# Earlier operand prefetch and engine rebalancing at the start of the FFN down projection

A Trainium2 kernel in Tile, reviewed for correctness before it was run.

## The reference

~~~python
import jax, jax.numpy as jnp
from jax import lax
import numpy as np
D_MODEL = 1024
BATCH = 1
SEQ = 1024
DEPTH = 2
N_MIXERS = 2
HG_HEADS = 8
HG_DK = D_MODEL // HG_HEADS
HG_DV = D_MODEL // HG_HEADS
HG_KDIM = HG_HEADS * HG_DK
HG_VDIM = HG_HEADS * HG_DV
HG_CHUNK = 64
N_HGRN = (DEPTH + 1) // 2
LRU_WIDTH = D_MODEL
LRU_BLOCKS = 4
LRU_BW = LRU_WIDTH // LRU_BLOCKS
CONV_WIDTH = 4
LRU_C = 8.0
N_LRU = DEPTH // 2
D_FF = ((8 * D_MODEL // 3 + 255) // 256) * 256
EPS = 1e-6
kernel_name = "hgrn2_rglru_interleaved_trunk"
def rmsnorm(x, w):
    xf = x.astype(jnp.float32)
    y = xf * lax.rsqrt(jnp.mean(xf * xf, axis=-1, keepdims=True) + EPS) * w.astype(jnp.float32)
    return y.astype(x.dtype)
def hgrn2_mixer(h, w_in, lb, norm_w, w_out):
    B, S, _ = h.shape
    C = HG_CHUNK
    nc = S // C
    proj = h @ w_in
    q, fl, v, g = jnp.split(proj, [HG_KDIM, 2 * HG_KDIM, 2 * HG_KDIM + HG_VDIM], axis=-1)
    q = jax.nn.silu(q.astype(jnp.float32))
    fl = fl.astype(jnp.float32)
    lbv = lb.astype(jnp.float32)
    log_f = jnp.logaddexp(jnp.log(lbv), jnp.log1p(-lbv) + jax.nn.log_sigmoid(fl))
    k = (1.0 - lbv) * jax.nn.sigmoid(-fl)
    def to_chunks(t, d):
        return t.reshape(B, nc, C, HG_HEADS, d).transpose(1, 0, 3, 2, 4)
    qc = to_chunks(q, HG_DK)
    kc = to_chunks(k, HG_DK)
    vc = to_chunks(v.astype(jnp.float32), HG_DV)
    bc = jnp.cumsum(to_chunks(log_f, HG_DK), axis=3)
    causal = jnp.tril(jnp.ones((C, C), dtype=bool))[:, :, None]
    def step(state, inp):
        qb, kb, vb, bb = inp
        rel = bb[:, :, :, None, :] - bb[:, :, None, :, :]
        decay = jnp.exp(jnp.where(causal, rel, -jnp.inf))
        scores = jnp.einsum('bhtk,bhtsk,bhsk->bhts', qb, decay, kb)
        o = jnp.einsum('bhts,bhsv->bhtv', scores, vb) + jnp.einsum('bhtk,bhkv->bhtv', qb * jnp.exp(bb), state)
        b_last = bb[:, :, -1, :]
        state = jnp.exp(b_last)[..., None] * state + jnp.einsum(
            'bhsk,bhsv->bhkv', kb * jnp.exp(b_last[:, :, None, :] - bb), vb)
        return state, o
    s0 = jnp.zeros((B, HG_HEADS, HG_DK, HG_DV), jnp.float32)
    _, oc = lax.scan(step, s0, (qc, kc, vc, bc))
    o = oc.transpose(1, 0, 3, 2, 4).reshape(B, S, HG_HEADS, HG_DV)
    o = o * lax.rsqrt(jnp.mean(o * o, axis=-1, keepdims=True) + EPS) * norm_w.astype(jnp.float32)
    o = o.reshape(B, S, HG_VDIM) * jax.nn.silu(g.astype(jnp.float32))
    return o.astype(h.dtype) @ w_out
def rglru_mixer(h, w_in, conv_w, conv_b, wa, ba, wx, bx, lam, w_out):
    B, S, _ = h.shape
    proj = h @ w_in
    y, u = jnp.split(proj, [LRU_WIDTH], axis=-1)
    y = jax.nn.gelu(y.astype(jnp.float32))
    u = u.astype(jnp.float32)
    u_pad = jnp.pad(u, ((0, 0), (CONV_WIDTH - 1, 0), (0, 0)))
    cw = conv_w.astype(jnp.float32)
    uc = conv_b.astype(jnp.float32)
    for tap in range(CONV_WIDTH):
        uc = uc + u_pad[:, tap:tap + S, :] * cw[tap]
    ub = uc.reshape(B, S, LRU_BLOCKS, LRU_BW)
    r = jax.nn.sigmoid(jnp.einsum('bsnc,ncd->bsnd', ub, wa.astype(jnp.float32)).reshape(B, S, LRU_WIDTH)
                       + ba.astype(jnp.float32))
    ig = jax.nn.sigmoid(jnp.einsum('bsnc,ncd->bsnd', ub, wx.astype(jnp.float32)).reshape(B, S, LRU_WIDTH)
                        + bx.astype(jnp.float32))
    log_a = -LRU_C * r * jax.nn.softplus(-lam.astype(jnp.float32))
    a = jnp.exp(log_a)
    b_in = jnp.sqrt(-jnp.expm1(2.0 * log_a)) * (ig * uc)
    def combine(left, right):
        a1, b1 = left
        a2, b2 = right
        return a1 * a2, a2 * b1 + b2
    _, hs = lax.associative_scan(combine, (a, b_in), axis=1)
    return (hs * y).astype(h.dtype) @ w_out
def swiglu(h, w_in, w_out):
    gate, up = jnp.split(h @ w_in, [D_FF], axis=-1)
    return (jax.nn.silu(gate) * up) @ w_out
def setup_inputs(seed: int = 0) -> dict:
    key = jax.random.key(seed)
    ks = jax.random.split(key, 24)
    f32 = jnp.float32
    D = D_MODEL
    def nrm(k, shape, fan_in):
        return jax.random.normal(k, shape, f32) * (fan_in ** -0.5)
    x = jax.random.normal(ks[0], (BATCH, SEQ, D), f32)
    norm_mix = 1.0 + 0.02 * jax.random.normal(ks[1], (DEPTH, D), f32)
    norm_ffn = 1.0 + 0.02 * jax.random.normal(ks[2], (DEPTH, D), f32)
    norm_final = 1.0 + 0.02 * jax.random.normal(ks[3], (D,), f32)
    hgrn_w_in = nrm(ks[4], (N_HGRN, D, 2 * HG_KDIM + 2 * HG_VDIM), D)
    hgrn_lb = 0.1 * jax.random.normal(ks[5], (N_HGRN + 1, HG_KDIM), f32)
    hgrn_norm = 1.0 + 0.02 * jax.random.normal(ks[6], (N_HGRN, HG_DV), f32)
    hgrn_w_out = nrm(ks[7], (N_HGRN, HG_VDIM, D), HG_VDIM)
    lru_w_in = nrm(ks[8], (N_LRU, D, 2 * LRU_WIDTH), D)
    lru_conv_w = nrm(ks[9], (N_LRU, CONV_WIDTH, LRU_WIDTH), CONV_WIDTH)
    lru_conv_b = 0.01 * jax.random.normal(ks[10], (N_LRU, LRU_WIDTH), f32)
    lru_wa = nrm(ks[11], (N_LRU, LRU_BLOCKS, LRU_BW, LRU_BW), LRU_BW)
    lru_ba = 0.01 * jax.random.normal(ks[12], (N_LRU, LRU_WIDTH), f32)
    lru_wx = nrm(ks[13], (N_LRU, LRU_BLOCKS, LRU_BW, LRU_BW), LRU_BW)
    lru_bx = 0.01 * jax.random.normal(ks[14], (N_LRU, LRU_WIDTH), f32)
    a0 = jax.random.uniform(ks[15], (N_LRU, LRU_WIDTH), f32, 0.9, 0.999)
    s = a0 ** (1.0 / LRU_C)
    lru_lambda = jnp.log(s) - jnp.log1p(-s)
    lru_w_out = nrm(ks[16], (N_LRU, LRU_WIDTH, D), LRU_WIDTH)
    ffn_w_in = nrm(ks[17], (DEPTH, D, 2 * D_FF), D)
    ffn_w_out = nrm(ks[18], (DEPTH, D_FF, D), D_FF)
    return {"x": x, "norm_mix": norm_mix, "norm_ffn": norm_ffn, "norm_final": norm_final,
            "hgrn_w_in": hgrn_w_in, "hgrn_lb": hgrn_lb, "hgrn_norm": hgrn_norm, "hgrn_w_out": hgrn_w_out,
            "lru_w_in": lru_w_in, "lru_conv_w": lru_conv_w, "lru_conv_b": lru_conv_b,
            "lru_wa": lru_wa, "lru_ba": lru_ba, "lru_wx": lru_wx, "lru_bx": lru_bx,
            "lru_lambda": lru_lambda, "lru_w_out": lru_w_out,
            "ffn_w_in": ffn_w_in, "ffn_w_out": ffn_w_out}
def reference(x, norm_mix, norm_ffn, norm_final, hgrn_w_in, hgrn_lb, hgrn_norm, hgrn_w_out,
              lru_w_in, lru_conv_w, lru_conv_b, lru_wa, lru_ba, lru_wx, lru_bx, lru_lambda, lru_w_out,
              ffn_w_in, ffn_w_out):
    lb_all = jnp.cumsum(jax.nn.softmax(hgrn_lb.astype(jnp.float32), axis=0), axis=0)
    for l in range(DEPTH):
        j = l // N_MIXERS
        hn = rmsnorm(x, norm_mix[l])
        if l % N_MIXERS == 0:
            mix = hgrn2_mixer(hn, hgrn_w_in[j], lb_all[j], hgrn_norm[j], hgrn_w_out[j])
        else:
            mix = rglru_mixer(hn, lru_w_in[j], lru_conv_w[j], lru_conv_b[j], lru_wa[j], lru_ba[j],
                              lru_wx[j], lru_bx[j], lru_lambda[j], lru_w_out[j])
        x = x + mix
        x = x + swiglu(rmsnorm(x, norm_ffn[l]), ffn_w_in[l], ffn_w_out[l])
    return rmsnorm(x, norm_final)
_drawn_inputs = setup_inputs
def setup_inputs(seed=0):
    import zlib
    import numpy as np
    out = dict(_drawn_inputs(seed))
    spreads = {}
    factors = {'norm_ffn': 2.933,
     'norm_final': 27.164,
     'hgrn_lb': 6.736,
     'hgrn_norm': 4.136,
     'lru_ba': 200.0,
     'lru_bx': 64.0,
     'lru_conv_b': 8.0,
     'lru_wa': 3.044}
    for name, (base, spread) in spreads.items():
        noise = np.random.default_rng([zlib.crc32(name.encode()), seed]).standard_normal(out[name].shape)
        drawn = base * np.exp(spread * noise) if base else spread * noise
        out[name] = __import__('jax').numpy.asarray(drawn.astype(out[name].dtype))
    for name, factor in factors.items():
        out[name] = (out[name] * factor).astype(out[name].dtype)
    return out
~~~

## The kernel before

This version passed the check below.

Parts that the change does not touch are left out, as marked.

~~~python
import math
from contextlib import ExitStack
import concourse.bass as bass
import concourse.tile as tile
from concourse import mybir
from concourse.masks import make_identity
from concourse._compat import with_exitstack
F32 = mybir.dt.float32
F32R = mybir.dt.float32r
I32 = mybir.dt.int32
U8 = mybir.dt.uint8
AF = mybir.ActivationFunctionType
ALU = mybir.AluOpType
P = 128
H = 512
EPS = 1e-6
GELU_C = 0.7978845608028654
N_ST, N_OUT = 7000.0, 1500.0
BLO = "010"
DELAY = {
    "n10": (7000.0, 3000.0),
    "n11": (6400.0, 2500.0),
# ... lines 23 to 27 left out
TAILS = (1, 3)
GRP = 4
LASTO = ((0, 0), None, (1, 0), None, (0, 1), (1, 1))
G_PL = 5500.0
LATE = 1
LASTC = 2
N_F, N_G = 2000.0, 2000.0
XC = 8, 0
Q1, Q2, Q3, Q4 = 4000.0, 600.0, 9000.0, 4
W_AT = (4, 6)
AHEAD = 3
NBT = 1
BT = ("F", "slab")
WL = "01000"
G_LV, G_PK, G_PU, G_PO, LAG = 1300.0, 1000.0, 1500.0, 5500.0, 1000.0
# ... lines 43 to 66 left out
):
    nc = tc.nc
    _, S, D = x.shape
    KT = D // P
    NHALF = S // H
    CPH = H // P
    DFF = ffn_w_out.shape[1]
    NH = hgrn_w_in.shape[2] // (4 * P)
    NB = lru_wa.shape[1]
    cp = ctx.enter_context(tc.tile_pool(name="const", bufs=1))
    sp = ctx.enter_context(tc.tile_pool(name="work", bufs=2))
    ps = ctx.enter_context(tc.tile_pool(name="psum", bufs=8, space=bass.MemoryType.PSUM))
    dp = ctx.enter_context(tc.tile_pool(name="spill", bufs=1, space=bass.MemoryType.DRAM))
# ... lines 80 to 93 left out
    BUFS = {"slab": 57, "x": 16, "raw": 6, "whi": 6, "wlo": 6, "F": 1}
    def t2k(tag, name, dtype=F32):
        return sp.tile([P, H], dtype, tag=tag, name=name, bufs=BUFS.get(tag, 2))
    def slab(name, dtype=F32):
        return t2k("slab", name, dtype)
    def psb(name):
        return ps.tile([P, H], F32, tag="p", name=name, bufs=8)
    def pe(ins):
        return keep(ins)
    ident = cp.tile([P, P], F32, name="ident")
    make_identity(nc, ident[:])
    ones = cp.tile([P, P], F32, name="ones")
    nc.vector.memset(ones[:], 1.0)
    identi = cp.tile([P, P], U8, name="identi")
    nc.vector.tensor_copy(identi[:], ident[:])
    masks = {}
    def make_mask(m):
        mf = t2k("D", f"mf{m}")[:, :P]
        keep(nc.gpsimd.memset(mf, 0.0))
        v = mf.rearrange("p (b h m) -> p b h m", h=2, m=m)[:, :, 1, :]
        keep(nc.gpsimd.memset(v, 1.0))
        nb = P // (2 * m)
        keep(
            nc.gpsimd.affine_select(
                out=v, in_=v, pattern=[[-2 * m, nb], [0, m]], compare_op=ALU.is_ge, fill=0.0, base=0, channel_multiplier=1
            )
        )
        keep(
            nc.gpsimd.affine_select(
                out=v, in_=v, pattern=[[2 * m, nb], [0, m]], compare_op=ALU.is_ge, fill=0.0, base=m - 1, channel_multiplier=-1
            )
        )
        mi = cp.tile([P, P], U8, name=f"mask{m}")
        keep(nc.gpsimd.tensor_copy(mi[:], mf))
        masks[m] = mi
    xT = {}
    xd = {(d, half): dp.tile([P, H], F32, name=f"xd{d}_{half}") for half in range(NHALF) for d in range(KT)}
# ... lines 131 to 152 left out
    def square_x(half, d):
        sq = t2k("A" if d else "u", f"sqx{half}_{d}")
        act(sq[:], xr[half, d][:], AF.Square)
        if d:
            keep(nc.gpsimd.tensor_tensor(sq0[half][:], sq0[half][:], sq[:], ALU.add))
        else:
            sq0[half] = sq
    def factors_x(half):
        st = sp.tile([P, CPH], F32, tag="st0", name=f"st0_{half}")
        sq = sq0[half][:].rearrange("p (c f) -> p c f", f=P)
        keep(nc.vector.tensor_reduce(st[:], sq, mybir.AxisListType.X, ALU.add))
        rs = cp.tile([P, CPH], F32, name=f"rsx{half}")
# ... lines 165 to 179 left out
    def load(name, src):
        raw = t2k("raw", f"raw_{name}")
        w = raw[:]
        if len(src.shape) == 3:
            w = w.rearrange("p (k f) -> p k f", k=src.shape[1])
        dma(w, src)
        return raw[:]
    def w_cols(name, w, c0, tag="w", lo_engine=None):
        src = w[:, c0 : c0 + P].rearrange("(k p) f -> p k f", p=P)
        raws = [load(f"{name}_{j}", src[:, 4 * j : 4 * j + 4, :]) for j in range(KT // 4)]
        res = []
        for j, raw in enumerate(raws):
            hi, lo = split(f"{name}_{j}", raw, tag, lo_engine)
            res += [(hi[:, k * P : (k + 1) * P], lo[:, k * P : (k + 1) * P]) for k in range(4)]
        return res
    def w_row(name, w, r, lo_engine=None, tag="w"):
        raws = [load(f"{name}_{j}", w[r : r + P, j * H : (j + 1) * H]) for j in range(D // H)]
        res = []
        for j, raw in enumerate(raws):
            hi, lo = split(f"{name}_{j}", raw, tag, lo_engine)
            res += [(hi[:, k * P : (k + 1) * P], lo[:, k * P : (k + 1) * P]) for k in range(4)]
        return res
# ... lines 202 to 220 left out
    def finish(c):
        while c in jobs:
            step(c)
    def gemm(pt, ops, first=True, last=True, skip=False, ns=648):
        n = len(ops)
        for i, ((wh, wl), (xh, xl)) in enumerate(ops):
            st = (first and i == 0, last and i == n - 1)
            pe(mm(pt, wh, xh, start=st[0], stop=False, skip_group_check=skip))
            pe(mm(pt, wh, xl, start=False, stop=False, skip_group_check=skip))
            pe(mm(pt, wl, xh, start=False, stop=st[1], skip_group_check=skip))
            tick(ns)
    def rsqrt(name, src, scale, n):
        m = sp.tile([P, n], F32, tag="rs_m", name=f"rm_{name}")
        ts(m[:], src, scale, EPS, ALU.mult, ALU.add)
        yi = sp.tile([P, n], I32, tag="rs_i", name=f"ri_{name}")
        ts(yi[:], m[:].bitcast(I32), -0.5, 1597463007.0, ALU.mult, ALU.add)
        y = yi[:].bitcast(F32)
        for it in range(3):
            a = sp.tile([P, n], F32, tag="rs_a", name=f"ra_{name}_{it}")
            yn = sp.tile([P, n], F32, tag="rs_y", name=f"ry_{name}_{it}")
# ... lines 241 to 257 left out
    def row_scale(name, rs, n_bc):
        dg = sp.tile([P, CPH, P], F32, tag="slab", name=f"dg_{name}", bufs=BUFS["slab"])
# ... lines 260 to 271 left out
    def norm_half(name, wname, wi, half):
# ... lines 273 to 276 left out
        for d in range(KT):
            h = slab(f"hf_{nm}_{d}")
            stt(h[:], half_of(d, half), pc(wname, wi * KT + d), bc[:], ALU.mult, ALU.mult)
            hi, lo = split(f"hn_{nm}_{d}", h[:], lo_engine=nc.gpsimd if d % 2 else None)
            hn[half].append((hi[:], lo[:]))
            yield 0.0
    sops = {}
    def norm_strassen(name, wname, wi, half):
# ... lines 285 to 295 left out
        if half == 0:
            sops["f"] = []
            for d in range(KT):
                h = normed(d)
                sops["f"].append(h)
                key = "11" if d < K2 else "21"
                sops.setdefault(key, []).append(split(f"b_{nm}_{d}", h[:], lo_engine=nc.gpsimd))
            return
        b11, b21 = sops["f"][:K2], sops["f"][K2:]
        pool = nc.gpsimd.tensor_tensor
        b12, t = [], []
        def part(key, j, src, on_pool=False):
            r, low = halves(f"{key}_{nm}_{j}", src[:], nc.gpsimd if on_pool else None)
            def end():
                low()
# ... lines 311 to 361 left out
    def hgrn(norms, after):
        w_in, w_out = hgrn_w_in[0], hgrn_w_out[0]
        KD = NH * P
        operand, side, second, factors, raws = norms
        ws0, omlb = [], []
        ats = [sp.tile([P, CPH, P], F32, tag="slab", name=f"at{i}", bufs=BUFS["slab"]) for i in range(2)]
        n_at = [0]
        state = {}
        def core(h, half, hd, qt, ft, kt, vt, sink, flags):
# ... lines 371 to 460 left out
            ss = sp.tile([P, CPH], F32, tag="ss", name=f"ss_{nm}")
# ... lines 462 to 485 left out
        def drain_tail(n=0):
            for c in cores[: max(len(cores) - n, 0)]:
                while c in cores and not c[2]["tail"]:
                    step(c)
        def value_split(hp, j, raw, lo_engine=None):
            hi, lo = split(f"v{hp}_{j}", raw, "w", lo_engine, bool(lo_engine))
            return [(hi[:, k * 2 * P : (k + 1) * 2 * P], lo[:, k * 2 * P : (k + 1) * 2 * P]) for k in range(2)]
        def value_weights(hp):
            raws = [value_load(hp, j) for j in range(KT // 2)]
            return [w for j, raw in enumerate(raws) for w in value_split(hp, j, raw)]
        def values_out(hp, half, c2, pv):
            vt = slab(f"vt_{hp}_{half}_{c2}")
# ... lines 498 to 502 left out
        def values_start(wv):
            pvs = [psb(f"pv_0_0_{c2}") for c2 in range(CPH // 2)]
            for k in range(-AHEAD, KT):
                if k + AHEAD < KT:
                    if k + AHEAD in (0, 2, 4, 6):
                        j = (k + AHEAD) // 2
                        wv.extend(value_split(0, j, raws[j], nc.gpsimd))
                    operand(0, k + AHEAD)
                if k < 0:
# ... lines 512 to 575 left out
        def out_w(hp, j, tag="w"):
            res = []
            for h in (2 * hp, 2 * hp + 1):
                hi, lo = split(f"ho{h}_{j}", load(f"ho{h}_{j}", w_out[h * P : (h + 1) * P, j * H : (j + 1) * H]), tag, nc.gpsimd)
                res.append((hi, lo))
            return res
        def out_half(hps, j, wss, hf):
            G = H // P
            pos = [psb(f"ho_{hps[0]}_{j * G + i}_{hf}") for i in range(G)] if len(hps) > 1 else [None] * G
            for n, (hp, ws) in enumerate(zip(hps, wss)):
                sk = sinks[2 * hp : 2 * hp + 2]
                first, end = n == 0, n == len(hps) - 1
                for i in range(G):
                    while cores and any(hf not in t for t in sk):
# ... lines 590 to 592 left out
                    ops = [((w[0][:, q], w[1][:, q]), (t[hf][0][:], t[hf][1][:])) for w, t in zip(ws, sk)]
                    gemm(pos[i][:], ops, first, end, len(hps) > 1)
                    if end:
                        add_x(j * G + i, hf, pos[i])
# ... lines 597 to 600 left out
        for h in range(NH):
# ... lines 602 to 606 left out
            if hd == 0:
                wv = value_weights(hp) if h else []
                if h == 0:
# ... lines 610 to 612 left out
                    for a in ats:
                        keep(nc.gpsimd.memset(a[:], 0.0))
                    factors.job = start(second())
                else:
                    vts = [values(hp, half, wv) for half in range(NHALF)]
            ws = ws0 if h == 0 else []
            for n, c0 in (("f", KD), ("q", 0), ("g", 3 * KD))[len(ws) :]:
                ws.append(w_cols(f"{n}{h}", w_in, c0 + h * P, "w" if h else "slab", nc.gpsimd if h else None))
            fix[0] = False
            gates = [unit(h, 0, hd, ws, vts[0], sink)]
# ... lines 623 to 663 left out
    def lru(norms, after):
        w_in, w_out = lru_w_in[0], lru_w_out[0]
        TB = lru_wa.shape[2] // P
        W = NB * TB * P
        tails, carry = {}, {}
        nhz, ncz = rates
        def conv_half(n, half, ws):
            res = []
            for i in range(TB):
# ... lines 673 to 683 left out
                if half + 1 < NHALF:
                    tails[c] = sp.tile([P, 3], F32, tag="tail", name=f"tail_{nm}")
# ... lines 686 to 688 left out
        def conv_w(n):
            return [w_cols(f"u{n * TB + i}", w_in, W + (n * TB + i) * P, "w", nc.gpsimd) for i in range(TB)]
        def gelu_w(c, tag="w"):
            return w_cols(f"y{c}", w_in, c * P, tag, nc.gpsimd)
        def gelu2(c, half, wy):
            nm = f"{c}_{half}"
# ... lines 695 to 702 left out
        def recur(n, ucs, y2s, res, hold):
            wab = []
            for gname, w in (("a", lru_wa[0]), ("x", lru_wx[0])):
                raw = load(f"{gname}{n}", w[n].rearrange("(k p) f -> p k f", p=P))
                wab.append(split(f"{gname}{n}", raw, "w", nc.gpsimd))
            for half in range(NHALF):
                gates, ths = [], []
# ... lines 710 to 735 left out
                for i in range(TB):
# ... lines 737 to 740 left out
                    keep(act(th[:], th[:], AF.Sqrt))
                    nc.gpsimd.tensor_tensor(ig[:], ig[:], uc[:], ALU.mult)
                    tt(th[:], th[:], ig[:], ALU.mult)
                    hs = t2k("A", f"hs_{nm}")
# ... lines 745 to 747 left out
                    if half + 1 < NHALF:
                        carry[c] = sp.tile([P, 1], F32, tag="carry", name=f"carry_{nm}")
# ... lines 750 to 765 left out
        def project_w(n, tag="w"):
            return [w_row(f"lo{n}_{i}", w_out, (n * TB + i) * P, nc.gpsimd, tag) for i in range(TB)]
        finish(norms[0])
        prev = None
# ... lines 770 to 799 left out
                        next(rec, None)
                        continue
                    i, half = what
                    wys[i] = wys.get(i) or gelu_w(c0 + i)
                    y2s[what] = gelu2(c0 + i, half, wys[i])
                    if what in hold:
                        mixed(n, i, half, y2s, my, hold)
                next(rec, None)
                break
            for half in recur(n, ucs, y2s, my, hold):
                for i in range(1, TB):
                    if (i, half) in y2s:
                        continue
                    wys[i] = wys.get(i) or gelu_w(c0 + i)
                    y2s[i, half] = gelu2(c0 + i, half, wys[i])
                    mixed(n, i, half, y2s, my, hold)
            if n < NB - 1:
                prev = my
        ws = project_w(NB - 2)
        project(NB - 2, prev, ws, [0])
        project(NB - 1, my, wl, [0])
        n0 = start(after(0))
        for d0 in range(0, KT, GRP):
            pos = [psb(f"po_l_{d0 + i}_1") for i in range(GRP)]
            for part, m, w in ((0, prev, ws), (1, my, wl)):
                for i in range(GRP):
                    ops = [(wt[d0 + i], (m[k, 1][0][:], m[k, 1][1][:])) for k, wt in enumerate(w)]
                    gemm(pos[i][:], ops, part == 0, part == 1, True)
            for i in range(GRP):
                add_x(d0 + i, 1, pos[i])
        return [n0, start(after(1))]
    def ffn(l, norms, after):
        w_in, w_out = ffn_w_in[l], ffn_w_out[l]
        NF = DFF // P
        K2 = KT // 2
        add = nc.gpsimd.tensor_tensor
        spilled = lambda n: [dp.tile([P, H], F32, name=f"{n}d{l}_{j}") for j in range(NF // 2)]
        hd = {k: spilled(f"h{k}") for k in ("b11", "b21", "b22", "t1", "t2", "t3", "t4")}
        wd = {k: spilled(f"w{k}") for k in ("s1", "s2", "s3", "s4")}
        def products(pts, name, srcs, op, first=True, w_lo=None):
            ws = [split(f"{name}_{i}", src, "w", w_lo) for i, src in enumerate(srcs)]
            for k in range(K2):
                q = slice(k * P, (k + 1) * P)
                while len(sops.get(op, ())) <= k:
                    step(norms[1])
                for pt, (hi, lo) in zip(pts, ws):
                    xh, xl = sops[op][k]
                    gemm(pt[:], [((hi[:, q], lo[:, q]), (xh[:], xl[:]))], first and k == 0, True, True)
        def product(pt, name, src, op, first=True):
            products([pt], name, [src], op, first)
        def quarter(f, up, j):
            src = w_in[j * D // 2 : (j + 1) * D // 2, up * DFF + f * P : up * DFF + (f + 1) * P]
            return load(f"fi{l}_{f}_{up}_{j}", src.rearrange("(k p) f -> p k f", p=P))
        def begin(f, c11=None):
            nm = f"{l}_{f}"
            c11 = c11 or t2k("x", f"c11_{nm}")
            a11, a12 = quarter(f, 0, 0), quarter(f, 0, 1)
            pa, pb = psb(f"pa_{nm}"), psb(f"pb_{nm}")
            w_lo = nc.gpsimd if f < 3 and BLO[f] == "1" else None
            products([pa], f"a11_{nm}", [a11], "11", True, w_lo)
            products([pb], f"a12_{nm}", [a12], "21", True, w_lo)
            act(c11[:], pa[:], AF.Copy)
            tt(c11[:], c11[:], pb[:], ALU.add)
            act(c11[:], c11[:], AF.Silu)
            return a11, a12, pa, c11
        def sums(f, a11, a12):
            a21, a22 = quarter(f, 1, 0), quarter(f, 1, 1)
            s1, s2 = t2k("D", f"s1_{l}_{f}")[:], t2k("E", f"s2_{l}_{f}")[:]
            add(s1, a21, a22, ALU.add)
            add(s2, s1, a11, ALU.subtract)
            add(a12, a12, s2, ALU.subtract)
            add(a11, a11, a21, ALU.subtract)
            return s1, s2, a11, a12, a22
        hidden, later = {}, []
        def spill(where, t):
            nc.sync.dma_start(where[:], t)
        def store(f, half, t):
            key = f"b{f % 2 + 1}{2 - half}"
            hidden[f, half] = t
            if key != "b12":
                spill(hd[key][f // 2], t[:])
            if (f ^ 1, half ^ 1) in hidden and len([k for k in hidden if k[0] // 2 == f // 2]) == 4:
                later.append((x_sums, f // 2))
        def x_sums(j):
            b12, b11, b22, b21 = [hidden.pop((f, half))[:] for f in (2 * j, 2 * j + 1) for half in range(2)]
            add(b11, b12, b11, ALU.subtract)
            spill(hd["t1"][j], b11)
            add(b12, b22, b12, ALU.subtract)
            spill(hd["t3"][j], b12)
            add(b22, b22, b11, ALU.subtract)
            spill(hd["t2"][j], b22)
            add(b21, b21, b22, ALU.subtract)
            spill(hd["t4"][j], b21)
        def w_sums(j):
            a = {}
            for r in range(2):
                for c in range(2):
                    a[r, c] = t2k("x", f"da{l}_{j}_{r}{c}")
                    src = w_out[(2 * j + c) * P : (2 * j + c + 1) * P, r * H : (r + 1) * H]
                    nc.sync.dma_start(a[r, c][:], src)
            a11, a12, a21, a22 = [a[k][:] for k in ((0, 0), (0, 1), (1, 0), (1, 1))]
            add(a22, a21, a22, ALU.add)
            spill(wd["s1"][j], a22)
            add(a21, a11, a21, ALU.subtract)
            spill(wd["s3"][j], a21)
            add(a11, a22, a11, ALU.subtract)
            spill(wd["s2"][j], a11)
            add(a12, a12, a11, ALU.subtract)
            spill(wd["s4"][j], a12)
        def sums_due():
            while later:
                f, j = later.pop(0)
                f(j)
        def rest(f, a11, a12, pa, c11):
            nm = f"{l}_{f}"
            s1, s2, s3, s4, a22 = sums(f, a11, a12)
            pc_, pd = psb(f"pc_{nm}"), psb(f"pd_{nm}")
            product(pa, f"s2_{nm}", s2, "t2", False)
            sums_due()
            u2 = t2k("x", f"u2_{nm}")
            act(u2[:], pa[:], AF.Copy)
            product(pc_, f"s1_{nm}", s1, "t1")
            product(pa, f"s3_{nm}", s3, "t3", False)
            u3 = t2k("u", f"u3_{nm}")
            act(u3[:], pa[:], AF.Copy)
            c22 = t2k("u", f"c22_{nm}")
            tt(c22[:], u3[:], pc_[:], ALU.add)
            product(pd, f"a22_{nm}", a22, "t4")
            tt(u3[:], u3[:], pd[:], ALU.subtract)
            tt(c11[:], c11[:], u3[:], ALU.mult)
            store(f, 0, c11)
            product(pc_, f"s4_{nm}", s4, "22", False)
            tt(u2[:], u2[:], pc_[:], ALU.add)
            act(u2[:], u2[:], AF.Silu)
            tt(u2[:], u2[:], c22[:], ALU.mult)
            store(f, 1, u2)
        def rest_pair(begun):
            F2 = range(len(begun))
            ss = [sums(f, *begun[f][:2]) for f in F2]
            banks = lambda n: [psb(f"{n}_{l}_{f}") for f in F2]
            col = lambda i: [t[i] for t in ss]
            p3, p7 = banks("p3"), banks("p7")
            products(p3, f"s4_{l}", col(3), "22", True, WLO[0])
            products(p7, f"s3_{l}", col(2), "t3", True, WLO[1])
            pas = [b[2] for b in begun]
            products(pas, f"s2_{l}", col(1), "t2", False, WLO[2])
            u2, u3 = [], []
            for f in F2:
                u2.append(t2k("x", f"u2_{l}_{f}"))
                u3.append(t2k("u", f"u3_{l}_{f}"))
                act(u2[f][:], pas[f][:], AF.Copy)
                tt(u3[f][:], u2[f][:], p7[f][:], ALU.add)
                tt(u2[f][:], u2[f][:], p3[f][:], ALU.add)
            p5, p4 = banks("p5"), banks("p4")
            products(p5, f"s1_{l}", col(0), "t1", True, WLO[3])
            for f in F2:
                tt(u2[f][:], u2[f][:], p5[f][:], ALU.add)
                act(u2[f][:], u2[f][:], AF.Silu)
                c22 = t2k("x", f"c22_{l}_{f}")
                tt(c22[:], u3[f][:], p5[f][:], ALU.add)
                tt(c22[:], c22[:], u2[f][:], ALU.mult)
                store(f, 1, c22)
            products(p4, f"a22_{l}", col(4), "t4", True, WLO[4])
            for f in F2:
                c11 = begun[f][3]
                tt(u3[f][:], u3[f][:], p4[f][:], ALU.subtract)
                tt(c11[:], c11[:], u3[f][:], ALU.mult)
                store(f, 0, c11)
        NJ, DG, TAIL = NF // 2, KT // 2, TAILS[l]
        sub, plus = ALU.subtract, ALU.add
        def fetch(name, src, tag="slab"):
            t = t2k(tag, f"ld_{name}")
            keep(nc.sync.dma_start(t[:], src))
            return t[:]
        def w_part(name, f, cols, tag="slab"):
            return fetch(name, w_out[f * P : (f + 1) * P, cols * H : (cols + 1) * H], tag)
        def pair(name, wsrc, xsrc, w_lo, tag):
            w = split(f"w{name}", wsrc, tag, w_lo)
            return w, split(f"x{name}", xsrc)
        def mul(pt, ops, first=False, tiles=range(DG), c=slice(0, H)):
            (wh, wl), (xh, xl) = ops
            for i in tiles:
                q = slice(i * P, (i + 1) * P)
                gemm(pt[i][:, c], [((wh[:, q], wl[:, q]), (xh[:, c], xl[:, c]))], first, True, True, c_ns(c))
        def c_ns(c):
            return 648.0 * (c.stop - c.start) / H
        def loads(r, j):
            nm = f"{l}_{r}_{j}"
            top, bot = 2 * j, 2 * j + 1
            if r == 0:
                tag = "x" if j < 2 else "slab"
                a11, b11 = w_part(f"a11{nm}", top, 0, tag), fetch(f"b11{nm}", hd["b11"][j][:], tag)
                return a11, b11, w_part(f"a12{nm}", bot, 0, tag), fetch(f"b21{nm}", hd["b21"][j][:], tag)
            if r == 3:
                return w_part(f"a22{nm}", bot, 1), fetch(f"t4{nm}", hd["t4"][j][:])
            keys = (("s2", "t2"), ("s1", "t1")) if r == 1 else (("s3", "t3"), ("s4", "b22"))
            return [fetch(f"{k}{nm}", d[k][j][:]) for ks in keys for k, d in zip(ks, (wd, hd))]
        def items(n, r, j, ld):
            nm = f"{l}_{r}_{j}"
            tag = "w" if r == 0 and j < 2 else "slab"
            first = pair(f"1{nm}", ld[0], ld[1], None if n < 2 else nc.gpsimd, tag)
            return first, pair(f"2{nm}", ld[2], ld[3], None, tag) if len(ld) > 2 else None
        def close_a(r):
            for i in range(DG):
                d, half = [(i, 1), (i, 0), (DG + i, 0), (DG + i, 1)][r]
                add_x(d, half, pa[i])
        def close_b(r):
            for i in range(DG):
                d, half = [(i, 1), (DG + i, 0), (i, 0)][r]
                add_x(d, half, pb[i])
        seq = [(r, j) for r in range(4) for j in range(NJ)]
        lds, its = {}, {}
        backs = {(0, 6): [(0, 1)], (1, 6): [(0, 0), (DG, 0)], (3, 4): [(DG, 1)]}
        def ahead(n, n_ld):
            for m in range(n_ld + 1):
                if n + m < len(seq) and n + m not in lds:
                    for d, half in backs.get(seq[n + m], ()):
                        bring_back(range(d, d + DG), half)
                    lds[n + m] = loads(*seq[n + m])
            if n < len(seq) and n not in its:
                its[n] = items(n, *seq[n], lds[n])
        WLO = [nc.gpsimd if c == "1" else None for c in WL]
        finish(norms[0])
        ex = [t2k(BT[i], f"c11_{l}_{2 + i}") for i in range(NBT)]
        begun = [begin(0), begin(1)] + [begin(2 + i, ex[i]) for i in range(NBT)]
        finish(norms[1])
        rest_pair(begun[:2])
        for f in range(2, 2 + NBT):
            rest(f, quarter(f, 0, 0), quarter(f, 0, 1), *begun[f][2:])
        made = []
        for f in range(2 + NBT, NF - 1):
            if f % 2 or f in (4, 8):
                later.append((w_sums, len(made)))
                made.append(f)
            rest(f, *begin(f))
        b0 = begin(NF - 1)
        for n in range(2):
            lds[n] = loads(*seq[n])
        rest(NF - 1, *b0)
        for n in range(2):
            its[n] = items(n, *seq[n], lds[n])
        sops.clear()
        pa, pb = [[psb(f"p{n}_{l}_{i}") for i in range(DG)] for n in "ab"]
        res = []
        late = None
        ahead(0, 3)
        for n, (r, j) in enumerate(seq):
            ahead(n + 1, 3)
            ahead(n + 2, 3)
            if n == 2:
                sums_due()
            for m in (3, 4, 5) if r == 3 else ():
                ahead(n + m, 1)
            ia, ib = its[n]
            if n < len(seq) - TAIL:
                mul(pa, ia, n == 0)
            elif n == len(seq) - 1:
                NC = CPH // LASTC if l else CPH
                if l:
                    final_squares(1, range(DG), 0, CPH)
                for c0 in range(0, CPH, NC):
                    c = slice(c0 * P, (c0 + NC) * P)
                    for i in range(DG):
                        for m in range(TAIL):
                            mul(pa, its[n - TAIL + 1 + m][0], tiles=[i], c=c)
                        if l:
                            xs = half_of(DG + i, 1)[:, c]
                            tt(xs, xs, pa[i][:, c], ALU.add)
                    if l:
                        res.append(start(after(1, c0, NC, DG)))
            if late:
                rb, jb, ops = late
                mul(pb, ops, rb < 2 and jb == 0)
                if jb == NJ - 1:
                    close_b(rb)
                    if rb == 2:
                        res.append(start(after(0)))
            late = ib and (r, j, ib)
            if j == NJ - 1 and (l == 0 or r < 3):
                close_a(r)
        return res if l else res + [start(after(1))]
    accs = {}
    def final_squares(half, ds, c0, n):
        q = slice(c0 * P, (c0 + n) * P)
        if half not in accs:
            accs[half] = t2k("u", f"accf{half}")
        acc = accs[half][:, q]
        for d in ds:
            xs = half_of(d, half)[:, q]
            if d == 0:
                act(acc, xs, AF.Square)
            else:
                sq = t2k("A", f"sqf{half}_{d}_{c0}")[:, : n * P]
                act(sq, xs, AF.Square)
                if d == KT - 1:
                    accs[half, c0] = sq
                else:
                    tt(acc, acc, sq, ALU.add)
        for d in ds:
            xs = half_of(d, half)[:, q]
            act(xs, xs, AF.Copy, scale=pc("fin", d))
    def final(half, c0=0, n=CPH, first=0):
        nm = f"fin{half}_{c0}"
        final_squares(half, range(first, KT), c0, n)
        yield N_ST if half == 0 else N_F
        st = psb(f"st_{nm}")
        for i in range(n):
            t = slice((c0 + i) * P, (c0 + i + 1) * P)
            pe(mm(st[:, i : i + 1], accs[half][:, t], ones[:, 0:1], start=True, stop=False))
            sq = accs[half, c0][:, i * P : (i + 1) * P]
            pe(mm(st[:, i : i + 1], sq, ones[:, 0:1], start=False, stop=True))
        rs = rsqrt(nm, st[:, :n], 1.0 / D, n)
        if half:
            yield N_G
        for i in range(n):
            t0 = half * H + (c0 + i) * P
            for g in range(KT // 4):
                pt = psb(f"pt{nm}_{i}_{g}")
                for j in range(4):
                    xs = half_of(4 * g + j, half)[:, (c0 + i) * P : (c0 + i + 1) * P]
                    pe(nc.tensor.transpose(pt[:, j * P : (j + 1) * P], xs, ident[:]))
                ot = slab(f"ot{nm}_{i}_{g}")
                if g % 2 and (half == 0 or c0):
                    ts(ot[:], pt[:], rs[:, i : i + 1], None, ALU.mult)
                else:
                    act(ot[:], pt[:], AF.Copy, scale=rs[:, i : i + 1])
                nc.sync.dma_start(out[0, t0 : t0 + P, g * H : (g + 1) * H], ot[:])
            if half == 0:
                yield N_OUT
    phases = [
        (hgrn, lambda hf: norm_strassen("n1", "ffn", 0, hf)),
        (lambda n, ah: ffn(0, n, ah), lambda hf: norm_half("n2", "mix", 1, hf)),
        (lru, lambda hf: norm_strassen("n3", "ffn", 1, hf)),
        (lambda n, ah: ffn(1, n, ah), final),
    ]
    vecs = [
        ("ffn", norm_ffn.rearrange("l (k p) -> (l k) p", p=P)),
        ("fin", norm_final.rearrange("(k p) -> k p", p=P)),
        ("lb", hgrn_lb.rearrange("l (k p) -> (l k) p", p=P)),
        ("hn", hgrn_norm.rearrange("l (k p) -> (l k) p", p=P)),
        ("cw", lru_conv_w.rearrange("j l (k p) -> (j l k) p", p=P)),
        ("cb", lru_conv_b.rearrange("l (k p) -> (l k) p", p=P)),
        ("ba", lru_ba.rearrange("l (k p) -> (l k) p", p=P)),
        ("bx", lru_bx.rearrange("l (k p) -> (l k) p", p=P)),
        ("lam", lru_lambda.rearrange("l (k p) -> (l k) p", p=P)),
    ]
    mix_rows = t2k("A", "mix_rows")[: 2 * KT, :P]
    dma(mix_rows, norm_mix.rearrange("l (k p) -> (l k) p", p=P))
    mix = cp.tile([P, 2 * KT], F32, name="mix")
    nrows = sum(v.shape[0] for _, v in vecs)
    prm = cp.tile([P, nrows], F32, name="prm")
    col = {"mix": 0}
    def load_rows():
        r0 = 0
        for name, v in vecs:
            dma(rows[r0 : r0 + v.shape[0], :], v)
            col[name] = r0
            r0 += v.shape[0]
    def turn_rows(o, src, n):
        pt = psb("prm_ps")
        pe(nc.tensor.transpose(pt[:, :n], src[:n, :], ident[:n, :n]))
        vcopy(o[:, :n], pt[:, :n])
    def pc(name, i):
        t = mix if name == "mix" else prm
        return t[:, col[name] + i : col[name] + i + 1]
    def pcs(name, i, n):
        return prm[:, col[name] + i : col[name] + i + n]
    def small(name, n=KT):
        return cp.tile([P, n], F32, name=name)
    def value_load(hp, j):
        src = hgrn_w_in[0][:, 2 * NH * P + hp * 2 * P : 2 * NH * P + (hp + 1) * 2 * P]
        return load(f"v{hp}_{j}", src.rearrange("(k p) f -> p k f", p=P)[:, 2 * j : 2 * j + 2, :])
    class factors:
        rs, bc, job = {}, {}, None
        @staticmethod
        def get(which, half):
            while half not in which:
                step(factors.job)
            return which[half]
    hn.update({0: [], 1: []})
    def operand(half, d):
        pt = turn_x(half, d)
        hi, lo = slab(f"hi_x{half}_{d}", F32R), slab(f"lo_x{half}_{d}", F32R)
        act(hi[:], pt[:], AF.Copy, scale=pc("mix", d))
        stt(lo[:], pt[:], pc("mix", d), hi[:], ALU.mult, ALU.subtract)
        if d % 8 < XC[half]:
            vcopy(half_of(d, half), pt[:])
        else:
            act(half_of(d, half), pt[:], AF.Copy)
        hn[half].append((hi[:], lo[:]))
    def scales(half, n_bc):
        factors.rs[half] = factors_x(half)
        bc = yield from row_scale(f"n0{half}", factors.rs[half], n_bc)
        factors.bc[half] = slab(f"bc0_{half}")
        act(factors.bc[half][:], bc[:], AF.Copy)
    first_scales = scales(0, 0.0)
    def side(k):
        if k < 4:
            square_x(0, 2 * k)
            square_x(0, 2 * k + 1)
        else:
            square_x(1, 2 * k - 8)
            square_x(1, 2 * k - 7)
        if k == 5:
            next(first_scales)
    def second():
        yield Q1
        next(first_scales, None)
        turn_rows(prm, rows, nrows)
        for d in range(KT):
            operand(1, d)
            yield Q2
            if d == Q4:
                last = scales(1, 0.0)
                next(last)
        yield Q3
        next(last, None)
    raws = []
    for d in range(KT):
        load_x(0, d)
        if d % 2 == 0:
            raws.append(value_load(0, d // 2))
    rows = t2k("F", "rows")[:, :P]
    for d in range(KT):
        load_x(1, d)
    load_rows()
    turn_rows(mix, mix_rows, 2 * KT)
    norms = [operand, side, second, factors, raws]
    for ph, ah in phases:
        norms = ph(norms, ah)
    for n in norms:
        finish(n)
_INS = [
    "x", "norm_mix", "norm_ffn", "norm_final", "hgrn_w_in", "hgrn_lb", "hgrn_norm", "hgrn_w_out",
    "lru_w_in", "lru_conv_w", "lru_conv_b", "lru_wa", "lru_ba", "lru_wx", "lru_bx", "lru_lambda",
    "lru_w_out", "ffn_w_in", "ffn_w_out",
]
_OUTS = [((1, 1024, 1024), "float32")]
def kernel(**inputs):
    import numpy as _np
# ... lines 1240 to 1245 left out
    for name in _INS:
        a = _np.ascontiguousarray(inputs[name])
        arrays[f"in_{name}_dram"] = a
        args.append(nc.dram_tensor(f"in_{name}_dram", a.shape, _mybir.dt.from_np(a.dtype), kind="ExternalInput").ap())
    for i, (shape, dtype) in enumerate(_OUTS):
        dt = _mybir.dt.from_np(_np.dtype(dtype))
        args.append(nc.dram_tensor(f"out_{i}_dram", shape, dt, kind="ExternalOutput").ap())
# ... lines 1253 to 1257 left out
~~~

## The change

The down projection of each FFN should start without waiting for its third operand set. That set (round 0, `j == 2`) is now fetched before the last `rest`, next to the two sets already fetched there. It is put in the `raw` staging tiles because the `slab` tiles are still full of up-projection operands. To relieve GpSimd at the phase change, the low parts of the first four weight splits stay on the default engine, and the last deferred `x_sums` moves from trip 2 to trip 5, just before the round-1 operands are requested.

~~~diff
--- before.py
+++ after.py
@@ -986,9 +986,9 @@
         def loads(r, j):
             nm = f"{l}_{r}_{j}"
             top, bot = 2 * j, 2 * j + 1
             if r == 0:
-                tag = "x" if j < 2 else "slab"
+                tag = "x" if j < 2 else "raw" if j < 3 else "slab"
                 a11, b11 = w_part(f"a11{nm}", top, 0, tag), fetch(f"b11{nm}", hd["b11"][j][:], tag)
                 return a11, b11, w_part(f"a12{nm}", bot, 0, tag), fetch(f"b21{nm}", hd["b21"][j][:], tag)
             if r == 3:
                 return w_part(f"a22{nm}", bot, 1), fetch(f"t4{nm}", hd["t4"][j][:])
@@ -996,9 +996,9 @@
             return [fetch(f"{k}{nm}", d[k][j][:]) for ks in keys for k, d in zip(ks, (wd, hd))]
         def items(n, r, j, ld):
             nm = f"{l}_{r}_{j}"
             tag = "w" if r == 0 and j < 2 else "slab"
-            first = pair(f"1{nm}", ld[0], ld[1], None if n < 2 else nc.gpsimd, tag)
+            first = pair(f"1{nm}", ld[0], ld[1], None if n < 4 else nc.gpsimd, tag)
             return first, pair(f"2{nm}", ld[2], ld[3], None, tag) if len(ld) > 2 else None
         def close_a(r):
             for i in range(DG):
                 d, half = [(i, 1), (i, 0), (DG + i, 0), (DG + i, 1)][r]
@@ -1032,9 +1032,9 @@
                 later.append((w_sums, len(made)))
                 made.append(f)
             rest(f, *begin(f))
         b0 = begin(NF - 1)
-        for n in range(2):
+        for n in range(3):
             lds[n] = loads(*seq[n])
         rest(NF - 1, *b0)
         for n in range(2):
             its[n] = items(n, *seq[n], lds[n])
@@ -1045,9 +1045,9 @@
         ahead(0, 3)
         for n, (r, j) in enumerate(seq):
             ahead(n + 1, 3)
             ahead(n + 2, 3)
-            if n == 2:
+            if n == 5:
                 sums_due()
             for m in (3, 4, 5) if r == 3 else ():
                 ahead(n + m, 1)
             ia, ib = its[n]
~~~

## The check

The check is the build for the chip, then a run in the instruction-level simulator with its race detector on. The run must end, and the outputs must be finite and agree with the reference within bounds. The ways it can end:

A. it passes
B. a data race: two accesses to the same memory (SBUF, PSUM or DRAM) that nothing orders, a PSUM bank conflict among them
C. a semaphore race: a wait that different increments can meet, or an increment or clear that is not ordered with a wait and can change what the wait sees
D. deadlock or hang: instructions wait on each other for ever, whether the build finds the cycle, the simulator stops, or the run times out
E. NaN or inf turns up in an output or on the way
F. wrong values: finite, but they differ from the reference by more than the check allows
G. a read of memory that was never written or still holds another tile's data, or an access out of bounds
H. the build refuses the kernel: no space, an operand or instruction that the hardware rules do not allow, or a check of the builder such as low-precision accumulation
I. the chip stops the program with an error

## The review, before the run

**Sizes.** `D_FF` is 2816, so `NF` = 22 and `NJ` = 11. `seq` indices 0 to 10 are round 0, and index 11 is `(1, 0)`.

**Later `sums_due()`.** All eleven `w_sums` entries are appended for f = 3, 4, 5, 7, 8, 9, 11, 13, 15, 17, 19, and the `sums_due()` inside `rest` drains them. After `rest(21)` only `(x_sums, 10)` is left. At trip 5, `ahead(6, 3)` and `ahead(7, 3)` have requested loads up to index 10, and round 0 reads only `b11` and `b21`. Index 11 is requested at trip 6, after the spills of `t1`..`t4`. No DRAM tile is read before it is written. Safe.

**`x` slots held longer.** The four hidden tiles of f = 20 and 21 now live to trip 5. Loads 0 and 1 take eight more. `backs[(0, 6)]` brings back four at trip 1. Even if none were freed, that makes 16, and `BUFS["x"]` is 16. The next bring-back is at `(1, 6)`. Safe.

**DRAM sources of the new prefetch.** `hd["b11"][2]` and `hd["b21"][2]` come from f = 4 and 5, spilled long before. Shapes are `[P, H]` FP32, as for the other loads. Safe.

**Low parts on another engine.** `None if n < 4` is the path the second pair already uses. Values and PSUM groups do not change. Safe.

**`raw` slots: the least trusted place.** `BUFS["raw"]` is 6. First writes to this tag, in code order around the last feature block, are:

- `b0 = begin(NF - 1)`: `a11, a12 = quarter(f, 0, 0), quarter(f, 0, 1)`, two tiles.
- `lds[2] = loads(*seq[2])`: four tiles, now tagged `raw`. Total six, so the tag is full.
- `rest(NF - 1, *b0)` calls `sums`: `a21, a22 = quarter(f, 1, 0), quarter(f, 1, 1)`, two more.

The tile `a21` needs one of the six to be released.

`a11` and `a12` cannot go. `sums` still reads and overwrites them (`add(a12, a12, s2, ...)`, `add(a11, a11, a21, ...)`), and both depend on `s1 = a21 + a22`.

The four prefetched tiles go only once `items(2, ...)` has split them. That call is traced after `rest`, in `ahead(2, 3)` of trip 0. Other work may be reordered, so the question is whether these splits can run before `a21` arrives. For `j == 2` they write `slab` tiles, and first writes within a tag keep code order.

Slab demand after `begin(21)`, in code order:

- x splits of `items(0)` and `items(1)`: 8.
- Loads 3, 4 and 5: 12, making 20.
- The first weight split of `items(2)`: 2, making 22. Only then can one `raw` tile be released.

Slab supply: `sops` has seven keys of `K2` = 4 pairs, which is 56 tiles of 57. The split helper's body is not shown, but no other tag has room for them. After `begin(21)` the keys `11` and `21` are dead, freeing 16, plus the one spare: 17. The other 40 belong to `t2`, `t1`, `t3`, `t4` and `22`, whose last readers are the products of `rest(21)`. The first of these multiplies `s2`, and `s2` needs `s1`, hence `a21`.

The slabs of `items(0)` do not come back early either. Their `mul` needs weight splits in `whi`/`wlo`, queued behind the five of `rest(21)`.

So 17 slabs are free where 22 are needed, and the circle closes. `a21` waits for a `raw` slot, which waits for the split of load 2, which by code order within `slab` waits for the first writes of loads 3 to 5, which `keep` holds behind the spills of `rest(21)`, which wait for its products, which wait for `a21`. The earlier version put only loads 0 and 1 here, in `x`, where 12 of 16 were live, so `raw` peaked at four.

The circle already stands in layer 0. The slot allocator should report it at build time as a deadlock. It is not a capacity refusal, because pool sizes are unchanged. The slab occupancy counted here rests partly on parts left out.

Chances: A 0.10, B 0.01, C 0.01, D 0.84, E 0.005, F 0.01, G 0.01, H 0.01, I 0.005.

Forecast: D

## The result

The version deadlocked.

~~~text
DeadlockException: Deadlock detected!
Tile raw_fi0_21_1_0_9740 (needed by I-9741, InstDMACopy from kernel.py::84) is waiting for a slot of tag 'raw' of pool 'work' (bufs=6); all of that tag's slots are held by ld_a110_0_2_9732, ld_a120_0_2_9736, ld_b110_0_2_9734, ld_b210_0_2_9738, raw_fi0_21_0_0_9675, raw_fi0_21_0_1_9677.
If the tiles on a line above must be live at the same time, raise bufs= for their tag or give some of them another tag.
  line 1253, in kernel: with _tile.TileContext(nc) as tc:
~~~

## The repair

A later version passed the same check. Against the failing version:

~~~diff
--- before.py
+++ after.py
@@ -904,21 +904,23 @@
             spill(wd["s3"][j], a21)
             add(a11, a22, a11, ALU.subtract)
             spill(wd["s2"][j], a11)
             add(a12, a12, a11, ALU.subtract)
             spill(wd["s4"][j], a12)
         def sums_due():
             while later:
                 f, j = later.pop(0)
                 f(j)
-        def rest(f, a11, a12, pa, c11):
+        def rest(f, a11, a12, pa, c11, then=None):
             nm = f"{l}_{f}"
             s1, s2, s3, s4, a22 = sums(f, a11, a12)
+            if then:
+                then()
             pc_, pd = psb(f"pc_{nm}"), psb(f"pd_{nm}")
             product(pa, f"s2_{nm}", s2, "t2", False)
             sums_due()
             u2 = t2k("x", f"u2_{nm}")
             act(u2[:], pa[:], AF.Copy)
             product(pc_, f"s1_{nm}", s1, "t1")
             product(pa, f"s3_{nm}", s3, "t3", False)
             u3 = t2k("u", f"u3_{nm}")
             act(u3[:], pa[:], AF.Copy)
@@ -1027,21 +1029,21 @@
         for f in range(2, 2 + NBT):
             rest(f, quarter(f, 0, 0), quarter(f, 0, 1), *begun[f][2:])
         made = []
         for f in range(2 + NBT, NF - 1):
             if f % 2 or f in (4, 8):
                 later.append((w_sums, len(made)))
                 made.append(f)
             rest(f, *begin(f))
         b0 = begin(NF - 1)
-        for n in range(3):
+        for n in range(2):
             lds[n] = loads(*seq[n])
-        rest(NF - 1, *b0)
+        rest(NF - 1, *b0, lambda: lds.update({2: loads(*seq[2])}))
         for n in range(2):
             its[n] = items(n, *seq[n], lds[n])
         sops.clear()
         pa, pb = [[psb(f"p{n}_{l}_{i}") for i in range(DG)] for n in "ab"]
         res = []
         late = None
         ahead(0, 3)
         for n, (r, j) in enumerate(seq):
             ahead(n + 1, 3)
~~~

## Which parts matter

Each of these was run through the same check:

- only the part of the repair at lines 913 to 916 (from `def rest(f, a11, a12, pa, c11):`) of the failing version: deadlocked, as before

## Why

The fault is the new prefetch of operand set 2 into the `raw` tag ahead of the last feature block's remaining raw loads. Two lines make it together: `for n in range(3):` before `rest(NF - 1, *b0)`, and `"raw" if j < 3` in `loads`. `BUFS["raw"]` is 6.

The first writes to `raw` come in this code order:

1. `b0 = begin(NF - 1)` loads `a11` and `a12` through `quarter`. These are `raw_fi0_21_0_0_9675` and `raw_fi0_21_0_1_9677`.
2. `loads(*seq[2])` fetches four tiles: `ld_a110_0_2_9732`, `ld_b110_0_2_9734`, `ld_a120_0_2_9736`, `ld_b210_0_2_9738`. The tag now holds six of six.
3. `rest` calls `sums`, whose `quarter(f, 1, 0)` loads `a21`. This is `raw_fi0_21_1_0_9740`, the waiter in the message.

The message lists exactly those six holders, and their closing numbers confirm the order. The waiter is last in code order, so one of the six earlier tiles must be released first.

`a11` and `a12` cannot be released. `sums` still updates them with `add(a12, a12, s2, ...)` and `add(a11, a11, a21, ...)`, and both updates need `a21`.

The four `ld_` tiles are released only when `items(2, ...)` has split them. That call stands after `rest`, in `ahead(2, 3)` of trip 0. For `j == 2` the weight split goes to `slab`.

By code order 20 other slabs come first: 8 splits of x for sets 0 and 1, and 12 for loads 3, 4 and 5. About 17 are free, because 40 still hold operands that the products of `rest(21)` read. Each of those products waits for `a21`: four read sums that follow from it, and `a22` comes after it in the `raw` order. So the circle closes.

The `raw` half of this is stated by the tool. The `slab` half is arithmetic from the printed code; the message prints no line about `slab`, and the body of `split` is left out.

The repair puts the load of set 2 behind `sums`, by `lambda: lds.update({2: loads(*seq[2])})` and `then()`. Now `a21` and `a22` take slots three and four, and two set-2 tiles take the rest. The other two set-2 tiles wait, but their holders no longer depend on them.

`a21` has its last reader inside `sums`. `a11` (as `s3`), `a12` (as `s4`) and `a22` are released by splits inside `rest`. So the repair cures the circle. It changes the order of the requests and raises no limit.

The edit to `rest` alone deadlocked as before, because nobody passes `then`. The working part is therefore the call site, `range(2)` with the lambda, which in turn needs the new parameter. Going back to `range(2)` without any hook, so that `ahead(0, 3)` loads set 2 after `rest`, looks sufficient as well but was not run.

The `raw` tag, `None if n < 4` and `if n == 5:` all stay in the version that passed. The last two play no part in the chain above. The tag deadlocked with the early request and passed with the later one.

## On a chip

The build stops with `DeadlockException`, so this version yields no program to harm a chip. If the same waits were placed on hardware by hand, the DMA of `a21` would never be issued; the Trainium skill's "Debugging Trainium Hangs" names an unsatisfiable set of dependencies or semaphore waits as a cause of a hang, but that was not run.

## The review in hindsight

The review forecast D and named the waiting tile, all six holders and layer 0, as the tool then printed them. The deciding step was to list the first writes to `raw` in code order across function calls ("two tiles", "Total six, so the tag is full", "two more"). It then asked of each holder what would release it.

It also argued against the escape that the splits might be reordered ahead, by counting 22 slabs wanted against 17 free. The tool's message neither confirms nor contradicts that count.

One statement is loose: "`raw` peaked at four" is what the last block itself needs. Tiles of the block before it may still be in flight, so the printed code does not fix the true peak. The forecast does not rest on it.

## What to carry to other kernels

When a prefetch is given a staging tag that other code already uses, list the first writes to that tag in code order, through the called functions, and count them against `bufs`. For each tile ahead of the first one that does not fit, find its last reader and ask whether that reader depends on the waiting tile. Here moving the same loads behind the two that the running block still needed removed the deadlock without any more slots. A prefetch whose release waits for the current work must not hold slots which that work has yet to request and cannot get otherwise.
